# A change to a kernel

A Trainium2 kernel in Tile for eight cores. Each change is traced through the code before it is run; then its result is given, and at the end why.

## The inputs

From the reference program:

~~~python
D_MODEL = 2048
BATCH = 1
SEQ = 1024
DEPTH = 1
N_META = 16
D_ATTN = D_MODEL // 2
D_LRU = D_MODEL // 2
N_HEADS = 8
HEAD_DIM = D_ATTN // (2 * N_HEADS)
V_DIM = 2 * HEAD_DIM
N_LRU_BLOCKS = 8
LRU_BLOCK = D_LRU // N_LRU_BLOCKS
CONV_WIDTH = 4
LRU_C = 8.0
N_BUCKETS = 32
MAX_DISTANCE = 128
Q_BLOCK = 128
NORM_EPS = 1e-6
SUBLN_EPS = 1e-5
D_IN = 4 * D_ATTN + 2 * D_LRU
NEG_INF = -1e30
kernel_name = "hymba_diffattn_rglru_block"
_first_inputs = setup_float32
_narrow_inputs = setup_float32
~~~

The reference program's inputs, by name, type and shape, before any split over the cores:

~~~text
x: bfloat16 [1, 1024, 2048]
meta_tokens: bfloat16 [16, 2048]
rel_bias: bfloat16 [32, 8]
norm_g: bfloat16 [1, 2048]
w_in: bfloat16 [1, 2048, 6144]
conv_w: bfloat16 [1, 4, 1024]
conv_b: bfloat16 [1, 1024]
w_a: bfloat16 [1, 8, 128, 128]
b_a: bfloat16 [1, 1024]
w_x: bfloat16 [1, 8, 128, 128]
b_x: bfloat16 [1, 1024]
lru_lambda: bfloat16 [1, 1024]
lam_q1: bfloat16 [1, 64]
lam_k1: bfloat16 [1, 64]
lam_q2: bfloat16 [1, 64]
lam_k2: bfloat16 [1, 64]
subln_g: bfloat16 [1, 128]
w_out: bfloat16 [1, 2048, 2048]
final_g: bfloat16 [2048]
~~~

## The kernel

This version passes the check below. Lines that stand in the diff are not repeated here, as marked.

~~~python
import math
import numpy as np
from concourse import mybir
import concourse.bass as bass
from concourse.masks import make_identity
BF = mybir.dt.bfloat16
F32 = mybir.dt.float32
ACT = mybir.ActivationFunctionType
ALU = mybir.AluOpType
AX = mybir.AxisListType
G = [list(range(8))]
W8 = ("core_a", "core_b", "hbm")
D = 2048
KT = 16
NM = 16
# ... lines 16 to 21 stand in the diff
        "b_a": (None, W8),
        "b_x": (None, W8),
        "lru_lambda": (None, W8),
        "w_a": (None, W8, None, None),
        "w_x": (None, W8, None, None),
        "w_out": (None, None, W8),
        "final_g": (W8,),
    }
def buckets():
    d = np.arange(128)
    big = 16 + (np.log(np.maximum(d, 1).astype(np.float32) / np.float32(16)) / np.float32(math.log(8.0)) * np.float32(16)).astype(np.int32)
    return np.where(d < 16, d, np.minimum(big, 31))
def kernel(tc, ins, outs):
    nc = tc.nc
    out = outs[0]
    x = ins["x"][0]
    from contextlib import ExitStack
    es = ExitStack()
    with es:
        cst = es.enter_context(tc.sbuf_pool(name="cst", bufs=1))
# ... lines 42 to 51 stand in the diff
            clock[0] += max(0.07, rhs.shape[-1] * 0.000514)
            nc.tensor.matmul(out, lhsT=lhsT, rhs=rhs, start=start, stop=stop)
# ... lines 54 to 62 stand in the diff
        make_identity(nc, ident[:])
        identf = cst.tile([128, 128], F32, name="identf")
        make_identity(nc, identf[:])
        anti = cst.tile([128, 128], BF, name="anti")
        nc.gpsimd.memset(anti[:], 0.0)
        nc.gpsimd.affine_select(out=anti[:], in_=anti[:], compare_op=ALU.not_equal, fill=1.0, base=-127,
                                pattern=[[1, 128]], channel_multiplier=1)
        ones = cst.tile([128, 128], F32, name="ones")
# ... lines 71 to 114 stand in the diff
        rtab = cst.tile([1, 367], BF, name="rtab")
        nc.gpsimd.memset(rtab[:], 0.0)
        nc.gpsimd.memset(rtab[:, 240:367], -1e30)
        bk = buckets()
        for bi in range(31):
            ds_ = np.nonzero(bk == bi)[0]
            lo, hi = 239 - int(ds_[-1]), 240 - int(ds_[0])
            nc.gpsimd.tensor_copy(rtab[:, lo:hi], rb[:, bi:bi + 1].to_broadcast([1, hi - lo]))
        bwin = cst.tile([128, 240], BF, name="bwin")
        rsrc = rtab[:]
        nc.gpsimd.dma_start(out=bwin[:], in_=bass.AP(rsrc.tensor, rsrc.offset, [[rsrc.ap[0][0], 1], [1, 128], [1, 240]]))
        prg = ps.tile([128, 16], BF, name="bk")
        tr(prg[:], pr[0:16, :], ident[0:16, 0:16])
        gcol = cst.tile([128, KT], F32, name="gcol")
        nc.vector.tensor_copy(gcol[:], prg[:])
        def fold_g(s, ns=1, eng=None):
# ... lines 131 to 171 stand in the diff
        Vm = cst.tile([NM, 128], BF, name="Vm")
# ... lines 173 to 195 stand in the diff
            vgs.add(j)
# ... lines 197 to 204 stand in the diff
            a0, b0 = CH[ci]
            yield 0.5
            while any(e[2] == ('l', ci - 1) for e in secs):
                yield 0.5
# ... lines 209 to 216 stand in the diff
            nc.vector.scalar_tensor_tensor(cv, uT[:, s0 + 2:s0 + 2 + n], cw[2], cv, ALU.mult, ALU.add)
# ... lines 218 to 233 stand in the diff
            yield 1.0
            while ci not in gls:
                yield 0.5
# ... lines 237 to 245 stand in the diff
            nc.scalar.activation(a2, a2, ACT.Sqrt)
            nc.vector.scalar_tensor_tensor(tg, tg, 1.0, gl, ALU.add, ALU.mult)
            yield 2.0
# ... lines 249 to 261 stand in the diff
        stage = {}
        def after(j, n):
            while stage.get(j, 9) < n:
                yield 0.3
        def attention(j):
            L = 128 * (j + 1)
            stage[j] = 0
            yield from after(j - 1, 1)
            N = L + NM
            split = N > 1024
            S, X = [], []
            for m in range(2):
                S.append(ps.tile([128, 1024], F32, name="s", bufs=2))
                X.append(ps.tile([128, NM], F32, name="bk") if split else None)
            segs = [([S[0][:, c:min(c + 512, N)], S[1][:, c:min(c + 512, N)]], c, min(512, N - c)) for c in range(0, min(N, 1024), 512)]
            if split:
                segs.append(([X[0][:], X[1][:]], 1024, NM))
            wc = max(0, 128 * j - 96)
            win = [(wc, N - wc, 240 - (N - wc))]
            for dst, c, w in segs:
                for m in range(2):
                    pr_ = slice(64 * m, 64 * m + 64)
                    hit = any(max(c, wc) < min(c + w, wc + ww) for wc, ww, _ in win)
                    mm(dst[m], lhsT=qT[pr_, j * 128:(j + 1) * 128], rhs=kT[pr_, c:c + w], start=True, stop=not hit)
            for wc, ww, b0 in win:
                for dst, c, w in segs:
                    lo, hi = max(c, wc), min(c + w, wc + ww)
                    if lo >= hi:
                        continue
                    for m in range(2):
                        mm(dst[m][:, lo - c:hi - c], lhsT=anti[:], rhs=bwin[:, b0 + lo - wc:b0 + hi - wc],
                                         start=False, stop=True)
            yield 0.3
            M = min(N, 1024)
            f = N / 1040
            yield from after(j - 2, 2)
            st = wk.tile([128, 16], F32, name="ast", bufs=4)
            E = [wk.tile([128, 1040], BF, name=f"e{m}") for m in range(2)]
            for m in range(2):
                nm = st[:, m:m + 1]
                nc.vector.reduce_max(nm, S[m][:, 0:M], axis=AX.X, negate=True)
                if split:
                    nc.vector.reduce_max(st[:, 4 + m:5 + m], X[m][:], axis=AX.X, negate=True)
                    nc.vector.tensor_tensor(nm, nm, st[:, 4 + m:5 + m], ALU.min)
                if m == 0:
                    yield 0.2 + 1.1 * f
            for m in range(2):
                nm = st[:, m:m + 1]
                e = E[m]
                nc.scalar.activation(e[:, 0:M], S[m][:, 0:M], ACT.Exp, bias=nm, accum_out=st[:, 2 + m:3 + m])
                if split:
                    nc.scalar.activation(e[:, M:N], X[m][:], ACT.Exp, bias=nm, accum_out=st[:, 6 + m:7 + m])
            stage[j] = 1
            yield 0.9 + 2.2 * f
            if split:
                for m in range(2):
                    nc.vector.tensor_tensor(st[:, 2 + m:3 + m], st[:, 2 + m:3 + m], st[:, 6 + m:7 + m], ALU.add)
            l1, l2 = st[:, 2:3], st[:, 3:4]
            nc.vector.reciprocal(st[:, 8:9], l2)
            nc.vector.scalar_tensor_tensor(st[:, 9:10], l1, nlam[:], st[:, 8:9], ALU.mult, ALU.mult)
            P = E[0]
            nc.vector.tensor_scalar(E[1][:, 0:N], E[1][:, 0:N], st[:, 9:10], None, ALU.mult)
            nc.vector.tensor_tensor(P[:, 0:N], E[1][:, 0:N], E[0][:, 0:N], ALU.add)
            nc.vector.scalar_tensor_tensor(st[:, 10:11], l1, 1e-5, l1, ALU.mult, ALU.mult)
            yield 0.9 + 1.0 * f
            yield from after(j - 2, 3)
            PT = wk.tile([128, NT, 128], BF, name="PT")
            PTm = wk.tile([NM, 128], BF, name="PTm")
            b = 0
            while b <= j:
                nb = min(4, j + 1 - b)
                tp = ps.tile([128, 4, 128], BF, name="bk")
                for i in range(nb):
                    tr(tp[:, i, :], P[:, NM + (b + i) * 128:NM + (b + i + 1) * 128], ident[:])
                if b == 0:
                    nc.scalar.copy(PT[:, b:b + nb, :], tp[:, 0:nb, :])
                else:
                    nc.vector.tensor_copy(PT[:, b:b + nb, :], tp[:, 0:nb, :])
                b += nb
            tp = ps.tile([NM, 128], BF, name="bk")
            tr(tp[:], P[:, 0:NM], ident[:])
            nc.vector.tensor_copy(PTm[:], tp[:])
            stage[j] = 2
            yield 1.0
            while j not in vgs:
                yield 0.3
            O = ps.tile([128, 128], F32, name="bk")
            for b in range(j + 1):
                mm(O[:], lhsT=PT[:, b, :], rhs=VG2[:, b, 0, :], start=b == 0, stop=False)
            mm(O[:], lhsT=PTm[:], rhs=Vm[:], start=False, stop=True)
            stage[j] = 3
            yield 0.3
            sq = wk.tile([128, 128], BF, name="sq")
            nc.scalar.activation(sq[:], O[:], ACT.Square, accum_out=st[:, 11:12])
            yield 0.6
            nc.vector.scalar_tensor_tensor(st[:, 12:13], st[:, 11:12], 1.0 / 128, st[:, 10:11], ALU.mult, ALU.add)
            nc.gpsimd.tensor_tensor(st[:, 13:14], st[:, 12:13], mhalf[:], ALU.pow)
            yield 1.2
            an = wk.tile([128, 128], BF, name="an")
            nc.vector.scalar_tensor_tensor(an[:], O[:], st[:, 13:14], VG2[:, j, 1, :], ALU.mult, ALU.mult)
            yield 0.7
            tp = ps.tile([128, 128], BF, name="bk")
            tr(tp[:], an[:], ident[:])
            at = wk.tile([128, 128], BF, name="at")
            nc.vector.tensor_scalar(at[:], tp[:], gsub[:], None, ALU.mult)
# ... lines 367 to 377 stand in the diff
            ci = [i for i, (a, b) in enumerate(CH) if a <= j < b][0]
            o = (j - CH[ci][0]) * 128
            p = ps.tile([128, 256], F32, name="bk")
            for r in range(8):
                mm(p[:], lhsT=rec_all[ci][:, r, o:o + 128], rhs=wo[:, 8 + r, :], start=r == 0, stop=False)
                if r == 3:
                    yield
            for r in range(8):
                mm(p[:], lhsT=att_all[j][:, r, :], rhs=wo[:, r, :], start=False, stop=r == 7)
                if r == 3:
                    yield
            ops[j] = p
        def outpost(j):
            p = ops[j]
            y = wk.tile([128, 256], F32, name="y")
            nc.vector.tensor_tensor(y[:], p[:], xs[:, j, :], ALU.add)
            z = wk.tile([128, 129], F32, name="z")
            sq = wk.tile([128, 256], BF, name="ysq", bufs=1)
            nc.scalar.activation(sq[:], y[:], ACT.Square, accum_out=z[:, 128:129])
            nc.vector.tensor_tensor(z[:, 0:128].bitcast(BF), y[:], fg[:], ALU.mult)
            yield 1.2
            allgather(z_all[j], z[:])
        def final(j):
            st = wk.tile([128, 2], F32, name="fst")
            zf = z_all[j][:]
            nc.vector.reduce_sum(st[:, 0:1], zf[:, :, 128], axis=AX.X)
            nc.vector.tensor_scalar(st[:, 0:1], st[:, 0:1], 1.0 / D, 1e-6, ALU.mult, ALU.add)
            nc.gpsimd.tensor_tensor(st[:, 1:2], st[:, 0:1], mhalf[:], ALU.pow)
            yield 1.0
            zz = z_all[j][:].bitcast(BF)[:, :, 0:256]
            nc.vector.tensor_scalar(zz, zz, st[:, 1:2], None, ALU.mult)
            nc.sync.dma_start(out=out[0, j * 128:(j + 1) * 128, :].rearrange("p (r c) -> p r c", r=8), in_=zz)
        secs = []
        def tick():
            while secs:
                e = min(secs, key=lambda v: v[1])
                if e[1] > clock[0]:
                    break
                try:
                    e[1] = max(e[1], clock[0] - 0.5) + next(e[0])
                except StopIteration:
                    secs.remove(e)
        def skip():
            clock[0] = max(clock[0], min(e[1] for e in secs))
            tick()
        def begin(gen, key):
            secs.append([gen, clock[0] + next(gen), key])
        def need(key):
            while any(e[2] == key for e in secs):
                skip()
        def unit(gen):
# ... lines 429 to 468 stand in the diff
            begin(attention(j), ('a', j))
        def opgen(j):
            yield 0.3
            yield from outpost(j)
            yield 3.5
            yield from final(j)
        def OP(j):
            need(('a', j))
# ... lines 477 to 497 stand in the diff
        nc.vector.tensor_copy(prm[:], prp[:])
        cw = [prm[:, 16 + i:17 + i] for i in range(4)]
        cb = prm[:, 20:21]
        hb = cst.tile([128, 2], F32, name="hb")
        nc.vector.tensor_scalar(hb[:], prm[:, 21:23], 0.5, None, ALU.mult)
        hba, hbx = hb[:, 0:1], hb[:, 1:2]
        sp = cst.tile([128, 4], F32, name="sp")
        nl = prm[:, 23:24]
        nc.vector.scalar_tensor_tensor(sp[:, 0:1], nl, -1.0, nl, ALU.mult, ALU.max)
        nc.scalar.activation(sp[:, 1:2], sp[:, 0:1], ACT.Exp, scale=-1.0)
        nc.scalar.activation(sp[:, 2:3], sp[:, 1:2], ACT.Ln, bias=1.0)
        nc.vector.tensor_scalar(sp[:, 3:4], nl, -1.0, 0.0, ALU.mult, ALU.max)
        sp4 = cst.tile([128, 2], F32, name="sp4")
        nc.vector.scalar_tensor_tensor(sp4[:, 0:1], sp[:, 2:3], 1.0, sp[:, 3:4], ALU.mult, ALU.add)
# ... lines 512 to 520 stand in the diff
        nc.vector.tensor_scalar(gsub[:], sgp[:], 0.4, None, ALU.mult)
        lt = wk.tile([128, 2, 64], F32, name="cv", bufs=1)
        ls = cst.tile([128, 4], F32, name="ls")
        nlam = cst.tile([128, 1], F32, name="nlam")
        for i in range(2):
            nc.vector.tensor_tensor(lt[:, i, :], lams[:, 2 * i, :], lams[:, 2 * i + 1, :], ALU.mult)
# ... lines 527 to 569 stand in the diff
~~~

## The check

Each version is built for the chip and then run in the instruction-level simulator with its race detector on. The run must end, and the outputs must be finite and agree with the reference within bounds. A version can fail by a data race, a semaphore race, a deadlock, NaN or inf, wrong values, a read of memory that it has not written, or a refusal by the build. The simulator fills memory that was never written with NaN and refuses most reads of bytes that still belong to an earlier tile. Tile gives a tile its slot at its first write; tiles of one tag take their slots in the order in which the code first writes them, while other ready work may be reordered; a deadlock over slots is found when the kernel is built. The race detector takes semaphore waits and drains, with what follows from them, as order. Queue order serves between TensorE's matmuls and transposes, except in the row-tile case below; on another engine it does not order a compute instruction's write after an earlier compute instruction's read, whatever the distance. It also counts as data races, when nothing orders them, two engines on one PSUM bank and 32-partition quadrant, reads included; two matmuls from different row tiles of one tiling mode into one bank and quadrant; and two Pool instructions in which different Q7 cores both read or both write the same 16 partitions, the cores being counted from each operand's start partition. A wait on an engine's compute instruction covers its earlier compute instructions. Most reads of SBUF or PSUM bytes last written under another tensor's name are refused, padding included.

## Change 1, to the kernel above

~~~diff
--- before.py
+++ after.py
@@ -16,6 +16,7 @@
 NT = 8
 def input_shard_spec():
     return {
+        "x": (None, W8, None),
         "rel_bias": (None, W8),
         "conv_w": (None, None, W8),
         "conv_b": (None, W8),
@@ -42,10 +43,14 @@
         wk = es.enter_context(tc.sbuf_pool(name="wk", bufs=2))
         ps = es.enter_context(tc.psum_pool(name="ps", bufs=4))
         att_all = [cst.tile([128, 8, 128], BF, name=f"att_all{j}") for j in range(NT)]
-        CH = [(0, 2), (2, 5), (5, 8)]
+        CH = [(0, 4), (4, 8)]
         rec_all = [cst.tile([128, 8, (b - a) * 128], BF, name=f"rec_all{i}") for i, (a, b) in enumerate(CH)]
         z_all = [cst.tile([128, 8, 129], F32, name=f"z_all{j}") for j in range(NT)]
-        cc = es.enter_context(tc.collective(replica_groups=G, shared_outs=[t[:] for t in att_all + rec_all + z_all], sems=19))
+        hp = [cst.tile([128, 8, 4, 128], BF, name=f"hp{g}") for g in range(4)]
+        RBA = cst.tile([128, 8, 129], F32, name="RBA")
+        xs = cst.tile([128, 8, 256], BF, name="xs")
+        shared = hp + [RBA, xs] + att_all + rec_all + z_all
+        cc = es.enter_context(tc.collective(replica_groups=G, shared_outs=[t[:] for t in shared], sems=len(shared)))
         sems = list(cc.sems)
         clock = [0.0]
         def mm(out, lhsT, rhs, start, stop):
@@ -54,9 +59,9 @@
         def tr(out, in_, idn):
             clock[0] += 0.08
             nc.tensor.transpose(out, in_, idn)
-        def allgather(dst, src):
+        def allgather(dst, src, **kw):
             s = sems.pop()
-            inc = cc.remote_dma_broadcast_einops(dst[:], src, remote_sem=s, repeat="R p f -> S p R f")
+            inc = cc.remote_dma_broadcast_einops(dst[:], src, remote_sem=s, **(kw or dict(repeat="R p f -> S p R f")))
             cc.wait_inc(s, inc, acquire=[dst[:]])
         es.enter_context(tc.manual_schedule())
         ident = cst.tile([128, 128], BF, name="ident")
@@ -71,44 +76,30 @@
         nc.vector.memset(ones[:], 1.0)
         mhalf = cst.tile([128, 1], F32, name="mhalf")
         nc.vector.memset(mhalf[:], -0.5)
-        xts = {}
-        def load_x(j):
-            t = wk.tile([128, D], BF, name="xt", bufs=5)
-            nc.sync.dma_start(out=t[:], in_=x[j * 128:(j + 1) * 128, :])
-            xts[j] = t
         wt = cst.tile([128, KT, 6, 128], BF, name="wt")
         wv = ins["w_in"][0].rearrange("(k p) (s c) -> p k s c", p=128, s=6)
         def load_w(s):
             nc.sync.dma_start(out=wt[:, :, s, :], in_=wv[:, :, s, bass.ds(pid * 128, 128)])
         pr = cst.tile([24, 128], BF, name="pr")
-        xm = wk.tile([128, D], BF, name="xt", bufs=5)
+        xo = cst.tile([128, D], BF, name="xo")
+        xm = cst.tile([NM, D], BF, name="xm")
         lams = wk.tile([128, 4, 64], BF, name="ta", bufs=1)
         rb_row = cst.tile([1, 32], BF, name="rb_row")
         wa = cst.tile([128, 2, 128], BF, name="wa")
-        nc.scalar.dma_start(out=xm[0:NM, :], in_=ins["meta_tokens"][:, :])
+        nc.sync.dma_start(out=xo[:, 0:1024], in_=x[:, 0:1024])
+        nc.scalar.dma_start(out=xo[:, 1024:2048], in_=x[:, 1024:2048])
         nc.scalar.dma_start(out=pr[0:16, :], in_=ins["norm_g"][0].rearrange("(k p) -> k p", p=128))
+        nc.scalar.dma_start(out=xm[:], in_=ins["meta_tokens"][:, :])
         nc.scalar.dma_start(out=rb_row[:], in_=ins["rel_bias"][:, :].rearrange("a b -> b a"))
-        load_x(0)
-        load_x(1)
         pid = nc.sync.partition_id()
         load_w(1)
         load_w(0)
-        load_x(2)
-        load_x(3)
-        load_x(4)
-        load_w(2)
-        load_w(3)
-        load_w(4)
-        load_w(5)
         nc.gpsimd.dma_start(out=pr[16:20, :], in_=ins["conv_w"][0])
         for i, n in enumerate(["conv_b", "b_a", "b_x", "lru_lambda"]):
             nc.gpsimd.dma_start(out=pr[20 + i:21 + i, :], in_=ins[n][:, :])
         nc.gpsimd.dma_start(out=wa[:, 0, :], in_=ins["w_a"][0, 0])
         nc.gpsimd.dma_start(out=wa[:, 1, :], in_=ins["w_x"][0, 0])
         sg_row = cst.tile([1, 128], BF, name="sg_row")
-        nc.sync.dma_start(out=sg_row[:], in_=ins["subln_g"][:, :])
-        for i, n in enumerate(["lam_q1", "lam_k1", "lam_q2", "lam_k2"]):
-            nc.sync.dma_start(out=lams[:, i, :], in_=ins[n][0].partition_broadcast(128))
         rb = cst.tile([1, 32], F32, name="rb")
         nc.gpsimd.tensor_copy(rb[:], rb_row[:])
         nc.gpsimd.tensor_scalar(rb[:], rb[:], rb[:, 31:32], None, ALU.subtract)
@@ -131,41 +122,41 @@
             for k in range(KT):
                 w_ = wt[:, k, s:s + ns, :]
                 (eng or nc.vector).tensor_scalar(w_, w_, gcol[:, k:k + 1], None, ALU.mult)
-        hT = cst.tile([128, KT, 1040], BF, name="hT")
-        rs = cst.tile([128, NT + 1, 4], F32, name="rs")
-        RB = cst.tile([128, 1040], F32, name="RB")
+        ho = cst.tile([128, 4, 4, 128], BF, name="ho")
+        hm = cst.tile([128, KT, NM], BF, name="hm")
+        rbo = cst.tile([128, 129], F32, name="rbo")
+        RBm = cst.tile([128, NM], F32, name="RBm")
+        rsm = cst.tile([NM, 1], F32, name="rsm")
         junk = cst.tile([128, D // 2], BF, name="junk")
-        def transp(src, n, col, early):
-            for g in range(2):
-                tp = ps.tile([128, 8, 128], BF, name="bk") if not early else ps.tile([128, 16, 128], BF, name="s", bufs=2)
-                for i in range(8):
-                    k = g * 8 + i
-                    tr(tp[:, i, 0:n], src[0:n, k * 128:(k + 1) * 128], ident[0:n, 0:n])
-                dst = hT[:, g * 8:(g + 1) * 8, col:col + n]
-                if g == 0:
-                    nc.scalar.copy(dst, tp[:, 0:8, 0:n])
-                else:
-                    nc.vector.tensor_copy(dst, tp[:, 0:8, 0:n])
-        dgs = {}
-        def stats(src, n, i):
-            ss, r = rs[0:n, i, 0:1], rs[0:n, i, 1:2]
+        def transp_own():
+            for g2 in range(2):
+                tp = ps.tile([128, 2, 4, 128], BF, name="s", bufs=2)
+                for g in range(2):
+                    for i in range(4):
+                        k = (g2 * 2 + g) * 4 + i
+                        tr(tp[:, g, i, :], xo[:, k * 128:(k + 1) * 128], ident[:])
+                    if g == 0:
+                        nc.scalar.copy(ho[:, g2 * 2 + g, :, :], tp[:, g, :, :])
+                    else:
+                        nc.vector.tensor_copy(ho[:, g2 * 2 + g, :, :], tp[:, g, :, :])
+                    allgather(hp[g2 * 2 + g], ho[:, g2 * 2 + g, :, :], repeat="R p k f -> S p R k f")
+        def transp_meta():
+            tp = ps.tile([128, KT, NM], BF, name="bk")
+            for k in range(KT):
+                tr(tp[:, k, :], xm[:, k * 128:(k + 1) * 128], ident[0:NM, 0:NM])
+            nc.vector.tensor_copy(hm[:], tp[:])
+        def stats(src, n, r, rb):
+            st = cst.tile([128, 3], F32, name=f"st{n}")
             for q in range(2):
-                sc, acc = src[0:n, q * 1024:(q + 1) * 1024], rs[0:n, i, 2 + q:3 + q]
-                nc.scalar.activation(junk[0:n, :], sc, ACT.Square, accum_out=acc)
-            yield 2.5
-            nc.vector.tensor_tensor(ss, rs[0:n, i, 2:3], rs[0:n, i, 3:4], ALU.add)
-            nc.vector.tensor_scalar(ss, ss, 1.0 / D, 1e-6, ALU.mult, ALU.add)
-            yield 0.3
-            nc.gpsimd.tensor_tensor(r, ss, mhalf[0:n, :], ALU.pow)
-            yield 1.0
-            dg = wk.tile([128, 128], F32, name="dg", bufs=3)
+                nc.scalar.activation(junk[0:n, :], src[0:n, q * 1024:(q + 1) * 1024], ACT.Square, accum_out=st[0:n, q:q + 1])
+            nc.vector.tensor_tensor(st[0:n, 2:3], st[0:n, 0:1], st[0:n, 1:2], ALU.add)
+            nc.vector.tensor_scalar(st[0:n, 2:3], st[0:n, 2:3], 1.0 / D, 1e-6, ALU.mult, ALU.add)
+            nc.gpsimd.tensor_tensor(r, st[0:n, 2:3], mhalf[0:n, :], ALU.pow)
+            dg = cst.tile([128, 128], F32, name=f"dg{n}")
             nc.vector.tensor_scalar(dg[0:n, 0:n], identf[0:n, 0:n], r, None, ALU.mult)
-            dgs[i] = dg
-        def rowb(n, i, col):
-            dg = dgs[i]
             bp = ps.tile([128, n], F32, name="bk")
             mm(bp[:], lhsT=ones[0:n, :], rhs=dg[0:n, 0:n], start=True, stop=True)
-            nc.scalar.copy(RB[:, col:col + n], bp[:])
+            nc.scalar.copy(rb, bp[:])
         kT = cst.tile([128, 1040], BF, name="kT")
         qT = cst.tile([128, 1024], BF, name="qT")
         VG2 = cst.tile([128, NT, 2, 128], BF, name="VG2")
@@ -173,23 +164,45 @@
         glT = cst.tile([128, 1024], BF, name="glT")
         uT = cst.tile([128, 3 + 1040], BF, name="uT")
         nc.vector.memset(uT[:, 0:3], 0.0)
-        def projT(s, c0, n, evac, pre=None):
-            p = ps.tile([128, n], F32, name="bk")
+        def xT(k, a, b):
+            return hp[k // 4][:, a:b, k % 4, :]
+        def v3(ap):
+            return ap.rearrange("p (t f) -> p t f", f=128)
+        def projT(s, ci, evac):
+            a, b = CH[ci]
+            p = ps.tile([128, b - a, 128], F32, name="bk")
             for k in range(KT):
-                mm(p[:], lhsT=wt[:, k, s, :], rhs=hT[:, k, c0:c0 + n], start=k == 0, stop=k == KT - 1)
+                mm(p[:], lhsT=wt[:, k, s, :], rhs=xT(k, a, b), start=k == 0, stop=k == KT - 1)
                 if k % 4 == 3 and k < KT - 1:
                     yield
-            if pre:
-                pre()
-            evac(p)
+            evac(p[:], RBA[:, a:b, 0:128])
+        def proj_meta(s, dst):
+            p = ps.tile([128, NM], F32, name="bk")
+            for k in range(KT):
+                mm(p[:], lhsT=wt[:, k, s, :], rhs=hm[:, k, :], start=k == 0, stop=k == KT - 1)
+            nc.vector.tensor_tensor(dst, p[:], RBm[:], ALU.mult)
+        def proj_kq():
+            p = [ps.tile([128, 8, 128], F32, name="s", bufs=2) for _ in range(2)]
+            for g in range(4):
+                for m in range(2):
+                    for h in range(2):
+                        for i in range(4):
+                            k = g * 4 + i
+                            mm(p[m][:, h * 4:h * 4 + 4, :], lhsT=wt[:, k, 1 - m, :], rhs=xT(k, h * 4, h * 4 + 4), start=k == 0, stop=k == KT - 1)
+            proj_meta(1, kT[:, 0:NM])
+            for h in range(2):
+                t = slice(h * 4, h * 4 + 4)
+                o = h * 512
+                nc.vector.tensor_tensor(v3(kT[:, NM + o:NM + o + 512]), p[0][:, t, :], RBA[:, t, 0:128], ALU.mult)
+                nc.vector.scalar_tensor_tensor(v3(qT[:, o:o + 512]), p[1][:, t, :], 0.125, RBA[:, t, 0:128], ALU.mult, ALU.mult)
         vgs = set()
         def proj_vg(j):
             p = ps.tile([128, 256], F32, name="bk")
             for k in range(KT):
-                mm(p[:], lhsT=hT[:, k, NM + j * 128:NM + (j + 1) * 128], rhs=wt[:, k, 2:4, :], start=k == 0, stop=k == KT - 1)
+                mm(p[:], lhsT=hp[k // 4][:, j, k % 4, :], rhs=wt[:, k, 2:4, :], start=k == 0, stop=k == KT - 1)
                 if k % 8 == 7 and k < KT - 1:
                     yield
-            nc.vector.tensor_scalar(VG2[:, j, :, :], p[:], rs[:, j, 1:2], None, ALU.mult)
+            nc.vector.tensor_scalar(VG2[:, j, :, :], p[:], RBA[:, j, 128:129], None, ALU.mult)
             tg = wk.tile([128, 128], BF, name="tg")
             nc.scalar.activation(tg[:], VG2[:, j, 1, :], ACT.Tanh, scale=0.5)
             nc.vector.scalar_tensor_tensor(VG2[:, j, 1, :], tg[:], 1.0, VG2[:, j, 1, :], ALU.add, ALU.mult)
@@ -197,8 +210,8 @@
         def proj_vmeta():
             p = ps.tile([NM, 128], F32, name="bk")
             for k in range(KT):
-                mm(p[:], lhsT=hT[:, k, 0:NM], rhs=wt[:, k, 2, :], start=k == 0, stop=k == KT - 1)
-            nc.vector.tensor_scalar(Vm[:], p[:], rs[0:NM, NT, 1:2], None, ALU.mult)
+                mm(p[:], lhsT=hm[:, k, :], rhs=wt[:, k, 2, :], start=k == 0, stop=k == KT - 1)
+            nc.vector.tensor_scalar(Vm[:], p[:], rsm[:], None, ALU.mult)
         hprev = [None]
         hs, gls = {}, {}
         def lru_a(ci):
@@ -209,8 +222,8 @@
             s0 = 0 if ci == 0 else NM + a0 * 128
             s1 = NM + b0 * 128
             n = s1 - s0
-            cv = wk.tile([128, 400], F32, name="cv", bufs=1)[:, 0:n]
-            cvb = wk.tile([128, 400], BF, name="cvb")[:, 0:n]
+            cv = wk.tile([128, 528], F32, name="cv", bufs=1)[:, 0:n]
+            cvb = wk.tile([128, 528], BF, name="cvb")[:, 0:n]
             nc.scalar.activation(cv, uT[:, s0:s0 + n], ACT.Identity, scale=cw[0], bias=cb)
             yield 0.9
             nc.vector.scalar_tensor_tensor(cv, uT[:, s0 + 1:s0 + 1 + n], cw[1], cv, ALU.mult, ALU.add)
@@ -218,16 +231,23 @@
             yield 1.2
             nc.vector.scalar_tensor_tensor(cvb, uT[:, s0 + 3:s0 + 3 + n], cw[3], cv, ALU.mult, ALU.add)
             yield 0.8
-            pa = ps.tile([128, n], F32, name="bk")
-            mm(pa[:], lhsT=wa[:, 0, :], rhs=cvb, start=True, stop=True)
-            px = ps.tile([128, n], F32, name="bk")
-            mm(px[:], lhsT=wa[:, 1, :], rhs=cvb, start=True, stop=True)
-            ta = wk.tile([128, 400], F32, name="ta", bufs=1)[:, 0:n]
-            ti = wk.tile([128, 400], F32, name="ti", bufs=1)[:, 0:n]
-            nc.scalar.activation(ta, pa[:], ACT.Tanh, scale=0.5, bias=hba)
-            nc.scalar.activation(ti, px[:], ACT.Tanh, scale=0.5, bias=hbx)
+            m0 = n - 512
+            pa = ps.tile([128, 512], F32, name="bk")
+            mm(pa[:], lhsT=wa[:, 0, :], rhs=cvb[:, m0:n], start=True, stop=True)
+            px = ps.tile([128, 512], F32, name="bk")
+            mm(px[:], lhsT=wa[:, 1, :], rhs=cvb[:, m0:n], start=True, stop=True)
+            ta = wk.tile([128, 528], F32, name="ta", bufs=1)[:, 0:n]
+            ti = wk.tile([128, 528], F32, name="ti", bufs=1)[:, 0:n]
+            nc.scalar.activation(ta[:, m0:n], pa[:], ACT.Tanh, scale=0.5, bias=hba)
+            nc.scalar.activation(ti[:, m0:n], px[:], ACT.Tanh, scale=0.5, bias=hbx)
+            if m0:
+                pm = ps.tile([128, 2, NM], F32, name="bk")
+                mm(pm[:, 0, :], lhsT=wa[:, 0, :], rhs=cvb[:, 0:m0], start=True, stop=True)
+                mm(pm[:, 1, :], lhsT=wa[:, 1, :], rhs=cvb[:, 0:m0], start=True, stop=True)
+                nc.scalar.activation(ta[:, 0:m0], pm[:, 0, :], ACT.Tanh, scale=0.5, bias=hba)
+                nc.scalar.activation(ti[:, 0:m0], pm[:, 1, :], ACT.Tanh, scale=0.5, bias=hbx)
             yield 1.0
-            a = wk.tile([128, 400], F32, name="a", bufs=1)[:, 0:n]
+            a = wk.tile([128, 528], F32, name="a", bufs=1)[:, 0:n]
             nc.scalar.activation(a, ta, ACT.Exp, scale=m4, bias=m4)
             nc.scalar.activation(ta, ta, ACT.Tanh, scale=p4, bias=p4)
             nc.vector.scalar_tensor_tensor(ti, ti, 1.0, cvb, ALU.add, ALU.mult)
@@ -237,9 +257,9 @@
             gl = gls[ci]
             nr = (b0 - a0) * 128
             off = n - nr
-            tg = wk.tile([128, 400], BF, name="tgl", bufs=1)[:, 0:nr]
+            tg = wk.tile([128, 528], BF, name="tgl", bufs=1)[:, 0:nr]
             nc.scalar.activation(tg, gl, ACT.Tanh, scale=0.5)
-            a2 = wk.tile([128, 400], F32, name="cv", bufs=1)[:, 0:n]
+            a2 = wk.tile([128, 528], F32, name="cv", bufs=1)[:, 0:n]
             nc.vector.tensor_tensor(a2, a, a, ALU.mult)
             nc.vector.scalar_tensor_tensor(a2, a2, 1.0, ta, ALU.add, ALU.mult)
             yield 1.2
@@ -249,13 +269,13 @@
             if ci == 0:
                 nc.vector.memset(a2[:, 0:1], 1.0)
             nc.vector.scalar_tensor_tensor(ti, ti, 0.5, a2, ALU.mult, ALU.mult)
-            h = wk.tile([128, 400], F32, name="hs", bufs=1)[:, 0:n]
+            h = wk.tile([128, 528], F32, name="hs", bufs=1)[:, 0:n]
             nc.vector.tensor_tensor_scan(h, a, ti, 0.0 if hprev[0] is None else hprev[0], ALU.mult, ALU.add)
             yield 1.0
             hl = wk.tile([128, 1], F32, name="hl")
             nc.vector.tensor_copy(hl[:], h[:, n - 1:n])
             hprev[0] = hl[:]
-            rc = wk.tile([128, 384], BF, name="rc")[:, 0:nr]
+            rc = wk.tile([128, 512], BF, name="rc")[:, 0:nr]
             nc.vector.scalar_tensor_tensor(rc, h[:, off:off + nr], 0.5, tg, ALU.mult, ALU.mult)
             yield 0.9
             allgather(rec_all[ci], rc)
@@ -367,11 +387,9 @@
             yield 0.5
             allgather(att_all[j], at[:])
         wo = cst.tile([128, KT, 256], BF, name="wo")
-        xs = cst.tile([128, NT, 256], BF, name="xs")
         fg = cst.tile([128, 256], BF, name="fg")
         def load_out():
             nc.sync.dma_start(out=wo[:], in_=ins["w_out"][0].rearrange("(k p) c -> p k c", p=128))
-            nc.sync.dma_start(out=xs[:], in_=x.rearrange("(t p) d -> p t d", p=128)[:, :, bass.ds(pid * 256, 256)])
             nc.sync.dma_start(out=fg[:], in_=ins["final_g"][:].partition_broadcast(128))
         ops = {}
         def outproj(j):
@@ -429,40 +447,15 @@
             for _ in gen:
                 tick()
             tick()
-        def cols(ci, meta):
+        def U(ci):
             a, b = CH[ci]
-            return (0 if ci == 0 and meta else NM + a * 128), NM + b * 128
-        def X(j):
-            if j not in xts:
-                load_x(j)
-            transp(xts[j], 128, NM + j * 128, j < 3)
-            tick()
-        def ST(j):
-            begin(stats(xts[j], 128, j), ('s', j))
-        def RBS(ci):
-            for j in range(*CH[ci]):
-                need(('s', j))
-            if ci == 0:
-                need(('s', NT))
-                rowb(NM, NT, 0)
-            for j in range(*CH[ci]):
-                rowb(128, j, NM + j * 128)
-        def U(ci):
-            p0, p1 = cols(ci, True)
-            unit(projT(4, p0, p1 - p0, lambda p: nc.vector.tensor_tensor(uT[:, 3 + p0:3 + p1], p[:], RB[:, p0:p1], ALU.mult)))
+            unit(projT(4, ci, lambda p, r: nc.vector.tensor_tensor(v3(uT[:, 3 + NM + a * 128:3 + NM + b * 128]), p, r, ALU.mult)))
             begin(lru_a(ci), ('l', ci))
         def GL(ci):
-            c0, c1 = cols(ci, False)
-            gl = glT[:, c0 - NM:c1 - NM]
+            a, b = CH[ci]
+            gl = glT[:, a * 128:b * 128]
             gls[ci] = gl
-            unit(projT(5, c0, c1 - c0, lambda p: nc.vector.tensor_tensor(gl, p[:], RB[:, c0:c1], ALU.mult)))
-        def K(ci):
-            p0, p1 = cols(ci, True)
-            unit(projT(1, p0, p1 - p0, lambda p: nc.vector.tensor_tensor(kT[:, p0:p1], p[:], RB[:, p0:p1], ALU.mult), lambda: RBS(ci)))
-        def Q(ci):
-            c0, c1 = cols(ci, False)
-            unit(projT(0, c0, c1 - c0, lambda p: nc.vector.scalar_tensor_tensor(
-                qT[:, c0 - NM:c1 - NM], p[:], 0.125, RB[:, c0:c1], ALU.mult, ALU.mult)))
+            unit(projT(5, ci, lambda p, r: nc.vector.tensor_tensor(v3(gl), p, r, ALU.mult)))
         def VG(j):
             unit(proj_vg(j))
         def A(j):
@@ -477,21 +470,17 @@
             need(('l', [i for i, (a, b) in enumerate(CH) if a <= j < b][0]))
             unit(outproj(j))
             begin(opgen(j), ('o', j))
-        transp(xm, NM, 0, True)
-        begin(stats(xm, NM, NT), ('s', NT))
-        X(0)
-        X(1)
-        ST(0)
-        fold_g(0, 2)
-        ST(1)
-        K(0)
-        X(2)
-        Q(0)
-        X(3)
-        ST(2)
-        X(4)
-        ST(3)
-        ST(4)
+        transp_own()
+        for s_ in (4, 2, 3, 5):
+            nc.vector.memset(wt[:, 0, s_, 0:1], 0.0)
+            load_w(s_)
+        transp_meta()
+        fold_g(1)
+        stats(xo, 128, rbo[:, 128:129], rbo[:, 0:128])
+        allgather(RBA, rbo[:])
+        allgather(xs, xo[:].rearrange("p (s c) -> p s c", s=8), rearrange="R p S f -> S p R f")
+        fold_g(0)
+        stats(xm, NM, rsm[:], RBm[:])
         prp = ps.tile([128, 24], BF, name="bk")
         tr(prp[:], pr[:], ident[0:24, 0:24])
         prm = cst.tile([128, 24], F32, name="prm")
@@ -512,9 +501,11 @@
         nc.vector.tensor_scalar(sp4[:, 1:2], sp4[:, 0:1], -4.0, None, ALU.mult)
         nc.vector.tensor_scalar(sp4[:, 0:1], sp4[:, 0:1], 4.0, None, ALU.mult)
         p4, m4 = sp4[:, 0:1], sp4[:, 1:2]
-        K(1)
-        Q(1)
-        fold_g(2, 2)
+        nc.sync.dma_start(out=sg_row[:], in_=ins["subln_g"][:, :])
+        for i, n in enumerate(["lam_q1", "lam_k1", "lam_q2", "lam_k2"]):
+            nc.sync.dma_start(out=lams[:, i, :], in_=ins[n][0].partition_broadcast(128))
+        load_out()
+        proj_kq()
         sgp = ps.tile([128, 1], BF, name="bk")
         tr(sgp[:], sg_row[:], ident[0:1, 0:1])
         gsub = cst.tile([128, 1], F32, name="gsub")
@@ -527,43 +518,28 @@
         nc.vector.reduce_sum(ls[:, 0:2], lt[:], axis=AX.X)
         nc.scalar.activation(ls[:, 2:4], ls[:, 0:2], ACT.Exp)
         nc.vector.scalar_tensor_tensor(nlam[:], ls[:, 3:4], -0.2, ls[:, 2:3], ALU.add, ALU.subtract)
+        for j in range(8):
+            A(j)
+        fold_g(4)
+        proj_meta(4, uT[:, 3:3 + NM])
+        U(0)
+        U(1)
         proj_vmeta()
         VG(0)
-        A(0)
-        load_x(5)
-        load_x(6)
-        load_x(7)
-        load_out()
         VG(1)
-        fold_g(4, 2)
+        fold_g(5)
+        GL(0)
         VG(2)
-        A(1)
-        U(0)
-        GL(0)
-        A(2)
         VG(3)
-        U(1)
-        A(3)
+        GL(1)
         VG(4)
-        GL(1)
-        X(5)
-        ST(5)
-        A(4)
-        X(6)
-        ST(6)
-        X(7)
-        ST(7)
-        K(2)
-        Q(2)
-        A(5)
-        U(2)
-        GL(2)
-        A(6)
         VG(5)
+        OP(0)
         VG(6)
+        OP(1)
         VG(7)
-        A(7)
-        for j in range(8):
+        OP(2)
+        for j in range(3, 8):
             OP(j)
         while secs:
             skip()
~~~

### Trace

1. The diff, hunk by hunk.
- `"x": (None, W8, None)`: each core gets 128 rows of x.
- `CH` becomes two chunks of 4. `hp` (4 tiles), `RBA` and `xs` join the shared outputs, with `sems=len(shared)`. `allgather` gains `**kw`.
- Loads: `xo` and `xm` replace the `xt` tiles. The weight loads for 2 to 5 move later, and so do the lams loads.
- `transp_own`, `transp_meta` and `stats` replace `transp`, `stats` and `rowb`.
- `xT`, `projT`, `proj_meta` and `proj_kq` use tags `bk` and `s`. `proj_vg` and `proj_vmeta` read `hp`, `hm`, `RBA` and `rsm`.
- `lru_a`: 400 becomes 528, and the gate matmuls split into 512 columns plus 16 in `pm`.
- `xs` is no longer loaded in `load_out`.
- `U` and `GL` are rewritten; `X`, `ST`, `RBS`, `K` and `Q` are dropped.
- Main order: all `A(j)` now come before `U`, `VG` and `GL`.

2. Semaphores: `len(shared)` = 4 + 1 + 1 + 8 + 2 + 8 = 24. The pops are 4 (`hp`), 1 (`RBA`), 1 (`xs`), 2 (`rec_all`), 8 (`att_all`) and 8 (`z_all`), 24 in all. Each gather has its own.

3. Space per partition. Removed: five 4 KiB `xt` slots, 33,280 B of `hT`, 4,160 B of `RB` and three 512 B `dg`. Added: 32 KiB of `hp`, 4,128 B of `RBA`, and `xo`, `xm` and `ho` at 4 KiB each. The lru tiles grow by roughly 4 KiB. `xs` keeps its size. The sum falls.

4. Are the new matmuls legal? `xT(k, a, b)` is [128, 4, 128], so 512 columns and one 2 KiB fp32 bank. In `proj_kq`, each `p[m]` covers two banks, and `h*4:h*4+4` keeps each group in its own bank. By the Trainium skill, a first matmul clears bits over its own bank only, so interleaving h=0 and h=1 is harmless. `pm` holds two groups in one bank, each one matmul, so neither accumulates after the other's clear.

5. First writers. `hm` comes from `transp_meta`, and `rsm` and `RBm` from `stats(xm, ...)`; `proj_kq` follows both. `RBA` and `xs` are filled by gathers with `acquire`. `uT[:, 3:19]` comes from `proj_meta(4, ...)` before `U(0)` starts `lru_a(0)`. `gls[0]` is set by `GL(0)`, and `lru_a` polls for it. These reads all have writers.

6. The moved `A(j)` calls. `begin` runs each attention to its first yield. A(0) emits its scores; A(1) to A(7) stop in `yield from after(j - 1, 1)`. Later they advance only in `tick()`, which the `U`, `VG` and `GL` units run. Formerly `VG(0)` came before `A(0)`, so attention 0 never stood at `while j not in vgs`. Now it does until `VG(0)`. Among the tags that bound this are `ast` with `bufs=4`, and `e0`, `e1` and `PT` with two each. Question: does a later attention take a slot whose owner still has unissued accesses?

7. Clock from A(0) at 0. `proj_meta(4)` costs 16 × 0.07 = 1.12. Each `U` costs 16 × 0.263 = 4.2, with a tick every 1.05, plus the attentions' own matmuls.
- About 2.5: attention 0 does its reductions and exps, `stage[0] = 1`.
- About 3.5 to 4.1: attention 1 does scores and exps, `stage[1] = 1`.
- About 5: attention 0 makes PT, `stage[0] = 2`, and then polls `vgs`. Attention 2 passes `after(0, 2)`.
- About 7: `stage[2] = 1` and `stage[1] = 2`. Attention 3 then passes `after(2, 1)` and `after(1, 2)`.
- About 9, within `U(1)`: `stage[3] = 1`.
- After that, attention 4 passes `after(3, 1)`, emits its scores, and waits in `after(2, 2)`.

`U(1)` ends past 11, and `proj_vmeta` and `VG(0)` add over 3. So when `vgs.add(0)` runs, attention 0 is at the `vgs` poll, attention 2 at `after(0, 3)`, and attention 4 at `after(2, 2)`. `st` tiles 0 to 3 fill all four `ast` slots.

8. The tick after `VG(0)`, clock C, about 1.05 after the previous tick. Pollers resume at max(own time, C−0.5). Attention 0 emits O, sets `stage[0] = 3` and yields 0.3, so it is next due near C−0.2.
- If attention 2 is polled after it, that happens at about C−0.5: `PT` and `PTm` are written and `stage[2] = 2`, with no yield between. Attention 4 then wakes by about C−0.2.
- If attention 2 was polled just before, both fall due near C−0.2. Attention 0, first in `secs`, emits the Square and yields 0.6, to about C+0.4. Attention 2 sets stage 2, its transposes moving the clock to about C+0.46. Attention 4 polls by about C+0.1.

Attention 4 then emits `st = wk.tile([128, 16], F32, name="ast", bufs=4)` and writes it with `nc.vector.reduce_max(nm, ...)`. Attention 0's `scalar_tensor_tensor(st[:, 12:13], ...)` comes at least 0.9 after O was emitted, so it is later in the code.

9. Can that write have a slot? Tile 4 is the fifth `ast` tile. Tile 0 still has its st[12], st[13] and `an` accesses to come. Tiles 1, 2 and 3 also lack their tails: attention 1 waits for `vgs` 1, and 2 and 3 have not reached O. So no slot is free. The `reduce_max` sits on the Vector queue in front of attention 0's `st[:, 12:13]` instruction, which is on the same engine and must come before tile 0's release. The Trainium skill calls VectorE strict FIFO. Each waits for the other.

10. Could reordering rescue it? The code enters `tc.manual_schedule()`, and the `after` gates exist to keep slot reuse behind earlier accesses. If the blocked first write were passed by ready st[12] work, the cycle would vanish; nothing printed defines the call exactly. The gate `after(j - 2, 2)` protects E, but guards `ast` only when stage 3 and the tail run far ahead. That margin went with the `VG` reorder.

11. Remaining place: `transp_own` has Scalar, Vector and TensorE on one bank of its `s` tile. Tile serializes engine pairs on one bank within a tensor, so no collision arises there.

12. Weighing. The riskiest place is the `ast` ring: four held slots and a fifth first write ahead of the accesses that free one. Both poll orders of step 8 give it. The forecast is a slot deadlock found at build; the residual doubt is the scheduler's freedom to pull ready work forward.

Verdict before the run: it deadlocks (chance of passing: 17 in 100).

### Result

The version deadlocked.

~~~text
concourse.bass_interp.DeadlockException: Deadlock detected!
Tile ast_697 (needed by I-700, InstTensorReduce from kernel.py::322) is waiting for a slot of tag 'ast' (without tag= or offset=, a tile's tag is its name) of pool 'wk' (bufs=4); all of that tag's slots are held by ast_514, ast_531, ast_576, ast_647.
Tile s_724 (needed by I-726, InstMatmult from kernel.py::58) is waiting for a slot of tag 's' (without tag= or offset=, a tile's tag is its name) of pool 'ps' (bufs=2); all of that tag's slots are held by s_677, s_678.
If the tiles on a line above must be live at the same time, raise bufs= for their tag or give some of them another tag.
Core 0, ins I-701, InstTensorScalarPtr from kernel.py::377 deadlocked waiting for instruction I-700, InstTensorReduce from kernel.py::322 to start in instruction I-701
Core 0, ins I-702, InstTensorTensor from kernel.py::378 deadlocked waiting for instruction I-701, InstTensorScalarPtr from kernel.py::377 to complete in instruction I-702
Core 0, ins I-716, InstReciprocal from kernel.py::340 deadlocked waiting for instruction I-701, InstTensorScalarPtr from kernel.py::377 to start in instruction I-716
Core 0, ins I-717, InstTensorScalarPtr from kernel.py::341 deadlocked waiting for instruction I-716, InstReciprocal from kernel.py::340 to complete in instruction I-717
Core 0, ins I-718, InstTensorScalarPtr from kernel.py::343 deadlocked waiting for instruction I-717, InstTensorScalarPtr from kernel.py::341 to complete in instruction I-718
Core 0, ins I-719, InstTensorTensor from kernel.py::344 deadlocked waiting for instruction I-718, InstTensorScalarPtr from kernel.py::343 to complete in instruction I-719
Core 0, ins I-720, InstTensorScalarPtr from kernel.py::345 deadlocked waiting for instruction I-719, InstTensorTensor from kernel.py::344 to start in instruction I-720
[cut]
~~~

## Trying a fix

Steps 8 and 9 found it: ast_697, needed by I-700, meets four held slots; s_724 is stuck behind it. Attention j must not start before attention j-4 has emitted `an`, its last `st` access. Separately, the diff drops `fold_g(2, 2)`, leaving `norm_g` out of values and gate.

~~~diff
--- before.py
+++ after.py
@@ -288,4 +288,5 @@
             stage[j] = 0
             yield from after(j - 1, 1)
+            yield from after(j - 4, 4)
             N = L + NM
             split = N > 1024
@@ -380,4 +381,5 @@
             an = wk.tile([128, 128], BF, name="an")
             nc.vector.scalar_tensor_tensor(an[:], O[:], st[:, 13:14], VG2[:, j, 1, :], ALU.mult, ALU.mult)
+            stage[j] = 4
             yield 0.7
             tp = ps.tile([128, 128], BF, name="bk")
@@ -525,4 +527,5 @@
         U(0)
         U(1)
+        fold_g(2, 2)
         proj_vmeta()
         VG(0)
~~~

At most four `ast` tiles are then live, with no more space used. Attention 0 waits only for `VG(0)`, so the gate can open. Placed before the scores, it also keeps attention 7's two `X` tiles from overlapping O of attention 3. The restored fold precedes every read of `wt` slices 2 and 3. The remaining risk is the four `bk` slots under the new interleaving, and a value or race fault that the build failure hid. Chance of passing: 77 in 100.

The patched version read memory that it had not written, or went out of bounds.

~~~text
concourse.bass_interp.WorkerFailure: Worker process crashed during simulation: 1 (exit code 1), 2 (exit code 1), 3 (exit code 1), 4 (exit code 1), 5 (exit code 1), 6 (exit code 1), 7 (exit code 1), 8 (exit code 1)
Worker 1 raised RuntimeError: Attempt to read data for sbuf tensor glT_228 (id: 57) accessed memory that's uninitialized
(The other workers' errors are in this exception's `raised`, and on stderr.)
~~~

### A second try, on top of the first

The slot fault is gone, and one that it hid shows: worker 1 reads unwritten bytes of glT_228; the other seven workers' messages are not printed. `GL` runs `gls[ci] = gl` before `unit(projT(5, ...))`. That unit ticks after each of three groups of matmuls and only then calls the evacuation that writes `gl`. Under the new order `lru_a(0)`, begun in `U(0)`, already polls `while ci not in gls` when `GL(0)` starts. The first of those ticks resumes it, and it emits `activation(tg, gl, ACT.Tanh, scale=0.5)` ahead of the write. Moving `A`, `U` and `VG` ahead of `GL(0)` set this off. The entry must appear only once the write has been emitted, for both chunks. `vgs.add(j)` and `ops[j] = p` already come after theirs.

~~~diff
--- before.py
+++ after.py
@@ -457,6 +457,6 @@
             a, b = CH[ci]
             gl = glT[:, a * 128:b * 128]
+            unit(projT(5, ci, lambda p, r: nc.vector.tensor_tensor(v3(gl), p, r, ALU.mult)))
             gls[ci] = gl
-            unit(projT(5, ci, lambda p, r: nc.vector.tensor_tensor(v3(gl), p, r, ALU.mult)))
         def VG(j):
             unit(proj_vg(j))
~~~

With the entry set after the unit, every read of `gl` is emitted after its evacuation, so each read follows a write. Both lru tails start later, but `VG(2)` and the following units tick them, and `need(('l', ...))` skips until they end; no cycle forms. Chunk 1's gate matmuls may now meet attention 7's `X` tiles, which with one projection tile still leave a `bk` slot. Wrong values or a race not yet reached remain possible. Chance of passing: 84 in 100.

The patched version passed the check.

The run confirms that both faults are cured in the check; it was not run on a chip. The `fold_g(2, 2)` hunk was never tested alone. "Attention j must not start" is too strong: only its `st` write has to wait. `A(0)`, `U(0)` and `VG(0)` already preceded `GL(0)`; what counts is that `U(1)`, `proj_vmeta`, `VG(0)` and `VG(1)` now stand between `U(0)` and `GL(0)`. No message shows "The first of those ticks"; the poll is due every 0.5 and the ticks are about 0.28 apart, so a later one may have resumed it.

## Why change 1 failed

A slot of `ast` frees only after its tile's last access, and under `tc.manual_schedule()` a first write waiting for one blocks later VectorE instructions, here those that lead to the release of attention 0's tile. The rule comes from the message and from `tc.manual_schedule()`, which keeps each engine's instructions in the order written. Before the change, `VG(0)` to `VG(4)` each preceded the `A` of the same number.

Second rule: an entry that a poller trusts goes up only after its write is emitted. Before the change, `GL(0)` directly followed `U(0)`, leaving `lru_a(0)` little time to reach its poll.

On a chip. The build stops while the instructions are being ordered, so no program exists and nothing reaches a chip.

The trace in hindsight. The forecast of a slot deadlock was right, and the cause is the real one. Steps 6, 9 and 10 decided it: the result settles step 10's doubt, since I-701 did not pass I-700.

Step 7 is false: "Each `U` costs 16 × 0.263 = 4.2" with a tick "every 1.05". `mm` uses `rhs.shape[-1]`, which is 128 here, so each matmul costs 0.07: `U` 1.12, ticks about 0.28. "`U(1)` ends past 11" falls with it: the end is near 3 × 1.12 = 3.4 plus the attentions' own matmuls. "`VG(0)` add over 3" is 1.12 + 1.12 = 2.24. Step 8's "about 1.05 after the previous tick" is 8 × 0.07 = 0.56. The stage positions and due times built on these are therefore unproven.

Step 5 closed `gls[0]` too soon: it took the entry for the write. The first try's run failed there, and the patched version, with the entry set after the unit, passed. Step 1 passed over the dropped `fold_g(2, 2)`, which the patched version restores.

To carry over. When a reorder lets several generator instances park before a late stage, count the slots each holds through its last access, and check that each ring has enough `bufs`, or that a gate holds the next first write back until the accesses that free a slot have been emitted. Check also that every entry they poll for is set after the write it stands for.
